# A change to a kernel

A Trainium2 kernel in raw Bass. Each change is traced through the code before it is run; then its result is given, and at the end why.

## The inputs

From the reference program:

~~~python
D_MODEL = 1024
BATCH = 1
SEQ = 256
DEPTH = 2
N_A_LAYERS = DEPTH // 2
N_B_LAYERS = DEPTH - N_A_LAYERS
RMS_EPS = 1e-6
RET_HEADS = D_MODEL // 256
RET_QK_DIM = D_MODEL // RET_HEADS
RET_V_DIM = 2 * D_MODEL // RET_HEADS
RET_IN_WIDTH = 6 * D_MODEL
RET_CHUNK = 128
RET_ROT_BASE = 10000.0
GN_EPS = 1e-6
ATT_HEADS = 16
ATT_HEAD_DIM = D_MODEL // ATT_HEADS
DIL_GROUPS = ((128, 1), (512, 4), (2048, 16))
N_GROUPS = 3
ATT_BLOCK = 128
ROPE_THETA = 500000.0
ROPE_DIMS = ATT_HEAD_DIM // 4
Q_WIDTH = N_GROUPS * ATT_HEADS * ATT_HEAD_DIM
D_FF = 2816
CONV_WIDTH = 3
MEM_LEN = 256
EPS = 1e-6
GLA_HEADS = 4
GLA_DV = 96
GLA_DK = 48
GLA_QK = GLA_HEADS * GLA_DK
GLA_WIDTH = GLA_HEADS * GLA_DV
GLA_GATE_RANK = 16
GLA_TAU = 16.0
GLA_CHUNK = 64
CONV_WIDTH_2 = 256
CONV_K = 3
MLA_HEADS = 6
MLA_NOPE = 64
MLA_ROPE = 32
MLA_V = 64
MLA_Q_RANK = 256
MLA_KV_RANK = 256
MLA_WIDTH = MLA_HEADS * MLA_V
ROPE_BASE = 10000.0
Q_BLOCK = 128
D_MIX = GLA_WIDTH + CONV_WIDTH_2 + MLA_WIDTH
def setup_inputs(seed=0):
    out = dict(first_inputs(seed))
    for name, value in second_inputs(seed + 1).items():
        if name != "x":
            out[name + "_2"] = value
    return out
def setup_inputs(seed=0):
    import zlib
    import numpy as np
    out = dict(_drawn_inputs(seed))
    spreads = {}
    factors = {'kv_norm': 3.264,
     'norm_ffn_post': 2.89,
     'ffn_conv_b': 2.833,
     'norm_mix_2': 4.492,
     'gla_b_gate_2': 44.078,
     'gla_norm_2': 64.0,
     'mla_q_norm_2': 8.0,
     'mla_kv_norm_2': 8.0,
     'norm_xattn_2': 29.041,
     'norm_mem_2': 27.652,
     'norm_final_2': 7.945}
    for name, (base, spread) in spreads.items():
        noise = np.random.default_rng([zlib.crc32(name.encode()), seed]).standard_normal(out[name].shape)
        drawn = base * np.exp(spread * noise) if base else spread * noise
        out[name] = __import__('jax').numpy.asarray(drawn.astype(out[name].dtype))
    for name, factor in factors.items():
        out[name] = (out[name] * factor).astype(out[name].dtype)
    return out
~~~

## The kernel

This version passes the check below. Parts that the changes do not touch are left out, as marked.

~~~python
from contextlib import ExitStack
import numpy as np
import concourse.bass as bass
from concourse import mybir
ALU = mybir.AluOpType
ACT = mybir.ActivationFunctionType
F32 = mybir.dt.float32
F32R = mybir.dt.float32r
I32 = mybir.dt.int32
AX_X = mybir.AxisListType.X
P = 128
SEQ = 256
# ... lines 13 to 51 left out
def weight_blocks():
    r = np.arange
    blocks = []
    for h in range(RET_HEADS):
        blocks.append(("block", "ret_w_in", 0, np.concatenate([r(RET_QK) + h * RET_QK, r(RET_QK) + D + h * RET_QK]), r(KD)))
        blocks.append(("block", "ret_w_in", 0, r(RET_V) + 2 * D + h * RET_V, r(KD)))
        blocks.append(("block", "ret_w_in", 0, r(RET_V) + 4 * D + h * RET_V, r(KD)))
    blocks.append(("out", "ret_w_out", 0, r(D), r(RET_KT)))
    def ffn(layer):
        for j in range(UPS):
            cols = np.concatenate([r(P) + (2 * j + u) * P + half * D_FF for u in range(2) for half in range(2)])
            blocks.append(("block", "ffn_w_up", layer, cols, r(KD)))
# ... lines 64 to 68 left out
    for b in range(PAIRS):
        cols = np.concatenate([r(ATT_HD) + g * gw + (2 * b + h) * ATT_HD for h in range(2) for g in range(NG)])
        blocks.append(("block", "att_w_kv", None, cols, r(KD)))
        blocks.append(("block", "att_w_kv", None, cols + NG * gw, r(KD)))
        blocks.append(("block", "att_w_q", 0, cols, r(KD)))
# ... lines 74 to 78 left out
    for l in range(DEPTH):
        blocks.append(("block", "mem_wk_2", l, mem, r(KD)))
        for cols in (part(9, 10), part(0, 1, 3), part(2)):
            blocks.append(("block", "w_in_2", l, cols, r(KD)))
        for u in range(2):
            blocks.append(("block", "mla_w_uq_2", l, r(3 * MQK) + u * 3 * MQK, r(2)))
        for u in range(2):
            blocks.append(("block", "mla_w_ukv_2", l, r(3 * P) + u * 3 * P, r(2)))
        for cols in (part(11, 12), part(4), pairs(5, 7), pairs(6, 8)):
            blocks.append(("block", "w_in_2", l, cols, r(KD)))
        blocks.append(("out", "w_out_2", l, r(D), np.array(MIX_TILES)))
        for n in ("mem_wv_2", "mem_wq_2"):
            blocks.append(("block", n, l, mem, r(KD)))
        blocks.append(("out", "mem_wo_2", l, r(D), r(MEM_H)))
    return blocks
def chunk_plan():
    chunks, starts, at = [], [], 0
    for kind, name, layer, cols, ks in weight_blocks():
        step = 4 if kind == "block" else 2
# ... lines 98 to 111 left out
def shape_tables():
# ... lines 113 to 115 left out
    ident = np.eye(P, dtype=f)
# ... lines 117 to 140 left out
    after = (same & (tok[:, None] > tok[None, :])).astype(f)
    inv = (f(1.0) / (f(10000.0) ** (np.arange(0, MROPE, 2, dtype=f) / f(MROPE)))).astype(f)
    sec = np.concatenate(causal + [upto, after, np.broadcast_to(inv, (P, MROPE // 2))], axis=1)
    return ident, np.ascontiguousarray(ret), np.ascontiguousarray(dil), np.ascontiguousarray(sec)
def hybrid_stack(nc, x_in, wstream, cols_in, rows_in, gate_in, mem_in, pos_in, ident_in, ret_in, dil_in, sec_in, out):
    chunks, starts, _ = chunk_plan()
# ... lines 147 to 149 left out
    with ctx:
        def sb(name, shape, dt=F32):
            return ctx.enter_context(nc.sbuf_tensor(name, shape, dt))
        def sem(name):
            return ctx.enter_context(nc.semaphore(name))
# ... lines 155 to 163 left out
        ident = sb("ident", [P, P])
# ... lines 165 to 185 left out
        pair = ctx.enter_context(nc.psum_tensor("pair", [P, 2, 2, 512], F32))
        bank = ctx.enter_context(nc.psum_tensor("bank", [P, 4, 512], F32))
# ... lines 188 to 242 left out
        upto, after = tables[:, 384:512], tables[:, 512:640]
# ... lines 244 to 263 left out
        drained_a = [sem(f"drained_by_act{i}") for i in range(2)]
        drained_v = [sem(f"drained_by_dve{i}") for i in range(2)]
# ... lines 266 to 272 left out
        dve_step, act_step = sem("dve_step"), sem("act_step")
# ... lines 274 to 279 left out
        max_ready, exp_done, p_turned = sem("max_ready"), sem("exp_done"), sem("p_turned")
        pt_act, pt_dve, head_done = sem("pt_by_act"), sem("pt_by_dve"), sem("head_done")
# ... lines 282 to 289 left out
        o_turned, o_split = sem("o_turned"), sem("o_split")
        conv_lo, gate_ready = sem("conv_lo"), sem("gate_ready")
        stored = sem("stored")
        class Walk:
            def __init__(self):
                self.chunk = self.block = 0
                self.n = {}
                self.by = [{"a": 0, "v": 0}, {"a": 0, "v": 0}]
# ... lines 298 to 302 left out
            def next_block(self, reader):
                p = self.block % 2
                before = dict(self.by[p])
                self.block += 1
                self.by[p][reader] += 1
                return p, self.by[p][reader], before
# ... lines 309 to 315 left out
        block = ctx.enter_context(nc.Block())
        @block.sync
        def _(sp):
# ... lines 319 to 341 left out
        @block.gpsimd
        def _(pool):
# ... lines 344 to 370 left out
            for _ in range(RET_HEADS):
# ... lines 372 to 386 left out
            pool.wait_ge(max_ready, ATT_HEADS)
# ... lines 388 to 396 left out
            for l in range(DEPTH):
# ... lines 398 to 400 left out
                pool.wait_ge(max_ready, mla_at(l) + 4)
# ... lines 402 to 419 left out
                if l + 1 < DEPTH:
                    pool.wait_ge(head_done, ATT_HEADS + (l + 1) * MLA_H)
# ... lines 422 to 426 left out
        @block.tensor
        def _(pe):
# ... lines 429 to 433 left out
            def begin_block(reader):
                p, _, before = w.next_block(reader)
                if before["a"]:
                    pe.wait_ge(drained_a[p], before["a"])
                if before["v"]:
                    pe.wait_ge(drained_v[p], before["v"])
# ... lines 440 to 444 left out
            def tokens(reader, hi, lo, k0=0, lhs_ready=None, between=(), tile=in_order):
# ... lines 446 to 451 left out
                while k < left:
# ... lines 453 to 455 left out
                    for s in range(len(ks)):
                        if lhs_ready is not None and s % 2 == 0:
                            lhs_ready(k, k + 2)
                        sl = slice(s * wd, (s + 1) * wd)
                        for t in range(NT):
                            mm = product(pair[:, p, t, 0:wd], tile(hi[:, k0 + k, :], t), tile(lo[:, k0 + k, :], t),
                                         whi[:, slot, sl], wlo[:, slot, sl], k == 0, k == left - 1)
                        k += 1
                        if s == len(ks) - 1:
                            mm.then_inc(chunk_used, 1)
                        if s % 2 and between:
                            between.pop(0)()
                    w.chunk += 1
            def features(reader, hi, lo, k0=0, lhs_ready=None, between=()):
                p = begin_block(reader)
                between = list(between)
                for k in range(0, KD, 4):
                    c = w.chunk
                    pe.wait_ge(lo_ready, c + 1)
                    slot = c % RING
                    for s in range(4):
                        if lhs_ready is not None and s % 2 == 0:
                            lhs_ready(k + s, k + s + 2)
                        for f in range(4):
                            sl = slice(s * 512 + f * P, s * 512 + (f + 1) * P)
                            kk = k0 + k + s
                            mm = product(pair[:, p, f // 2, (f % 2) * SEQ:(f % 2 + 1) * SEQ],
                                         whi[:, slot, sl], wlo[:, slot, sl], hi[:, kk, :], lo[:, kk, :],
                                         k + s == 0 and f % 2 == 0, k + s == KD - 1)
                        if s == 3:
                            mm.then_inc(chunk_used, 1)
                        if s % 2 and between:
                            between.pop(0)()
                    w.chunk += 1
            def to_model(hi, lo, tiles, first, last, into=None, between=()):
                between = list(between)
                c = w.chunk
                pe.wait_ge(lo_ready, c + 1)
                slot = c % RING
                if into is None:
                    into = [bank[:, 2 * t:2 * t + 2, :] for t in range(NT)]
                todo = [(s, nb, t) for s in range(len(tiles)) for nb in range(2) for t in range(NT)]
                if last:
                    todo.sort(key=lambda i: (i[2], i[2] * i[1]))
                for i, (s, nb, t) in enumerate(todo):
                    k = tiles[s]
                    sl = slice(s * D + nb * 512, s * D + (nb + 1) * 512)
                    tk = slice(t * P, (t + 1) * P)
                    mm = product(into[t][:, nb, :], hi[:, k, tk], lo[:, k, tk], whi[:, slot, sl],
                                 wlo[:, slot, sl], first and s == 0, last and s == len(tiles) - 1)
                    if last and i in (len(todo) // 2 - 1, 3 * len(todo) // 4 - 1):
                        mm.then_inc(half_summed, 1)
                    if i == len(todo) - 1:
                        mm.then_inc(chunk_used, 1)
                    if (i + 1) % 4 == 0 and between:
                        between.pop(0)()
                w.chunk += 1
            sums_read = []
            def summed_in_pairs():
                into, sums_read[:] = [], []
                for t in range(NT):
                    p = begin_block("v")
                    into.append(pair[:, p, :, :])
                    sums_read.append((drained_v[p], w.by[p]["v"]))
                return into
            def nothing():
                pass
            def turn(src, ks, dst):
                for i, k in enumerate(ks):
                    for t in range(NT):
                        o = dst[:, (i * NT + t) * P:(i * NT + t + 1) * P]
                        mm = pe.transpose(o, src[:, t, k * P:(k + 1) * P], ident[:, :])
                mm.then_inc(turned, 1)
            def loaded(t, k):
                if k == 0:
                    pe.wait_ge(x_in_sem[t], 16)
            def added(t, k):
                if t and k == 0:
                    pe.wait_ge(x_half, w.up("x_half"))
                elif k == 0 or t and k == KD // 2:
                    pe.wait_ge(x_ready, w.up("x"))
            def summed(t, k):
                if t and k == 0:
# ... lines 539 to 554 stand in the diff
                if half == 0:
                    pe.wait_ge(mem_normed, NT * (l + 1))
                for g in range(2):
                    for i in range(2):
                        k = 4 * half + 2 * g + i
                        for t in range(NT):
                            mm = pe.transpose(pair[:, p, g, (i * NT + t) * P:(i * NT + t + 1) * P],
                                              memx[l][:, t, k * P:(k + 1) * P], ident[:, :])
                    mm.then_inc(mem_turned, 1)
            def spread_rows():
                pe.wait_ge(x_rstd_ready, w.up("x_rstd", NT))
                for t in range(NT):
                    mm = pe.matmul(bank[:, 0, t * P:(t + 1) * P], x_rstd[:, t:t + 1].to_broadcast([P, P]), ident[:, :], start=True, stop=True)
                mm.then_inc(rstd_spread, 1)
                w.up("spread")
            def spread_phases():
                pe.wait_ge(q_lo, 2)
                pe.wait_ge(x_rstd_ready, w.up("x_rstd", NT))
                phase = ident[:, :].rearrange("p (j t) -> p j t", t=NT)
                for t in range(NT):
                    rows = slice(t * P // NT, (t + 1) * P // NT)
                    for f in range(NT):
                        mm = pe.matmul(bank[rows, 0, f:f + 1], phase[:, :, f], x_rstd[:, t:t + 1], start=True, stop=True)
                mm.then_inc(rstd_spread, 1)
                w.up("spread")
            pe.wait_ge(consts_in, 32)
            ready = turn_rows(loaded)
            def ret_scores(h):
                q, k = r_qk[h % 2][:, 0, :], r_qk[h % 2][:, 1, :]
                pe.wait_ge(rotated, 2 * (h + 1))
                if h:
                    pe.wait_ge(turned_lo, w.at("turn"))
                for kt in range(NT):
                    n = SEQ - kt * P
                    for d in range(2):
                        mm = pe.matmul(bank[:, 0, kt * SEQ:kt * SEQ + n], k[:, d * SEQ + kt * P:d * SEQ + (kt + 1) * P],
                                       q[:, d * SEQ + kt * P:(d + 1) * SEQ], start=d == 0, stop=d == 1)
                mm.then_inc(scored, 1)
            def ret_mix(h):
                pe.wait_ge(masked, 2 * (h + 1))
                pe.wait_ge(drained_a[r_vpair[h][0]], r_vpair[h][1])
                if h:
                    pe.wait_ge(z_ready, h)
                v = r_v[h % 2]
                pe.matmul(bank[:, 1, :], r_sc[:, 0:P], v[:, 0, :], start=True, stop=True)
                pe.matmul(bank[:, 2, :], r_sc[:, P:2 * P], v[:, 0, :], start=True, stop=False)
                pe.matmul(bank[:, 2, :], r_sc[:, 2 * P:3 * P], v[:, 1, :], start=False, stop=True).then_inc(mixed, 1)
            def ret_turn(h):
                pe.wait_ge(z_ready, h + 1)
                turn(r_z, (0, 1), bank[:, 3, :])
                turn(r_z, (2, 3), bank[:, 0, :])
                w.up("turn", 2)
            r_vpair = {}
            for h in range(RET_HEADS):
                features("v", ahi, alo, lhs_ready=ready, between=() if h else [spread_rows])
                if h:
                    ret_scores(h - 1)
                tokens("a", ahi, alo)
                p = (w.block - 1) % 2
                r_vpair[h] = (p, w.by[p]["a"])
                if h:
                    ret_mix(h - 1)
                tokens("a", ahi, alo)
                if h:
                    ret_turn(h - 1)
            into = summed_in_pairs()
            base = w.at("turn") - 2 * (RET_HEADS - 1)
            last = RET_HEADS - 1
            follow = {0: lambda: ret_scores(last), 1: lambda: ret_mix(last), 3: lambda: ret_turn(last)}
            for i in range(RET_KT // 2):
                pe.wait_ge(turned_lo, base + i + 1)
# ... lines 626 to 632 stand in the diff
                        features("v", ahi, alo, lhs_ready=ready if j == 0 else None, between=() if j else [spread_rows])
                    if j == 1:
                        pe.wait_ge(turned_lo, w.at("turn"))
                    if l and j == MEM_AT:
                        mem_turn(0, 0)
                    if j:
                        i = j - 1
                        pe.wait_ge(gv_lo, base + i + 1)
                        to_model(bhi, blo, (2 * (i % 4), 2 * (i % 4) + 1), i == 0, i == UPS - 1)
                    if l and j == MEM_AT:
                        mem_turn(0, 1)
                w.up("gv", UPS)
            ffn(0)
            def dil_turn(b):
                pe.wait_ge(roped, 4 * (b + 1))
                if b:
                    pe.wait_ge(pt_act, 2 * b)
                    pe.wait_ge(pt_dve, 2 * b)
                for r in range(3):
                    for i in range(2):
                        src, tile = (d_k, 2 * r + i) if 2 * r + i < 3 else (d_q, 2 * r + i - 3)
                        for t in range(NT):
                            mm = pe.transpose(bank[:, r, (i * NT + t) * P:(i * NT + t + 1) * P],
                                              src[:, t, tile * P:(tile + 1) * P], ident[:, :])
                    mm.then_inc(qk_turned, 1)
            def spot(g, qt):
                if g == 1:
                    return 2 * 512 + qt * P
                return qt * 512 + (0 if g == 0 else DIL_KEYS[0])
            flat = bank[:, 0:3, :].rearrange("p a b -> p (a b)")
            def dil_scores(b, h):
                if h == 0:
                    pe.wait_ge(qk_out, 3 * (b + 1))
                else:
                    pe.wait_ge(pt_act, 2 * b + 1)
                    pe.wait_ge(pt_dve, 2 * b + 1)
                for qt in range(NT):
                    for g in range(NG):
                        i = h * NG + g
                        rows = slice((i % 2) * ATT_HD, (i % 2 + 1) * ATT_HD)
                        n = DIL_KEYS[g]
                        k0 = 0 if n == SEQ else qt * P
# ... lines 675 to 693 stand in the diff
                    for a, (g, kt) in enumerate(todo):
                        i = h * NG + g
                        at = qt * DIL_W + a * P
# ... lines 697 to 711 stand in the diff
                if b == 0:
                    at[3] = spread_phases
                if b:
                    c = b - 1
                    at[2] = lambda c=c: dil_turn(c)
                    at[4] = lambda c=c: dil_scores(c, 0)
                    at[7] = lambda c=c: dil_pturn(c, 0)
                    at[9] = lambda c=c: (dil_mix(c, 0), dil_scores(c, 1))
                if b >= 2:
                    at[0] = lambda c=b - 2: dil_pturn(c, 1)
                    at[2] = lambda c=b - 2: (dil_mix(c, 1), dil_turn(c + 1))
                    at[5] = lambda c=b - 2: dil_oturn(c)
                steps = [at[i] for i in range(12)]
                tokens("a", bhi, blo, lhs_ready=ready if b == 0 else None, between=steps[0:4], tile=by_phase)
                tokens("a", bhi, blo, between=steps[4:8], tile=by_phase)
                p = (w.block - 1) % 2
                d_vpair[b] = (p, w.by[p]["a"])
                if b == 0:
                    pe.wait_ge(q_lo, KD)
                tokens("a", ahi, alo, between=steps[8:12], tile=by_phase)
            c = PAIRS - 1
# ... lines 733 to 739 stand in the diff
            ffn(1)
            def drained(reader):
                p = (w.block - 1) % 2
                return ({"a": drained_a, "v": drained_v}[reader][p], w.by[p][reader])
            for l in range(DEPTH):
                ready = []
                def turn_first():
                    if l == 0:
                        pe.wait_ge(post_ready, 2 * (1 + 3))
                    ready.append(turn_rows(summed if l else added))
                features("a", bhi, blo, k0=KD, between=[nothing, nothing, turn_first])
                ready = ready[0]
                tokens("v", ahi, alo, lhs_ready=ready, between=[spread_rows])
                pe.wait_ge(spread_out, w.at("spread"))
                cn_done = drained("v")
                tokens("a", ahi, alo)
                gqk_done = drained("a")
                pe.wait_ge(*cn_done)
                turn(m_cn, (0, 1), bank[:, 0, :])
                turn(m_cn, (2, 3), bank[:, 1, :])
                cn_turned = w.up("turn", 2)
                ga, gd = 7 * l, 14 * l
                def gla_rank():
                    pe.wait_ge(*gqk_done)
                    for t in range(NT):
                        mm = pe.transpose(bank[0:GLA_RANK, 2, t * P:(t + 1) * P], m_gqk[:, t, 2 * GQK:2 * GQK + GLA_RANK], ident[:, :])
                    mm.then_inc(gla_pe, 1)
                def gla_logits():
                    pe.wait_ge(gla_act, ga + 1)
                    for t in range(NT):
                        mm = pe.matmul(bank[:, 3, t * GQK:(t + 1) * GQK], g_lr[0:GLA_RANK + 1, t * P:(t + 1) * P],
                                       wgate[:, l * GQK:(l + 1) * GQK], start=True, stop=True)
                    mm.then_inc(gla_pe, 1)
                def gla_sums():
                    pe.wait_ge(gla_dve, gd + 2)
                    for t in range(NT):
                        pe.matmul(bank[:, 0, t * GQK:(t + 1) * GQK], upto, g_la[:, t, :], start=True, stop=True)
                        mm = pe.matmul(bank[:, 1, t * GQK:(t + 1) * GQK], after, g_la[:, t, :], start=True, stop=True)
                    for h in range(GLA_H):
                        for i, c in enumerate((1, 2)):
                            rows = slice((c % 2) * GLA_C, (c % 2 + 1) * GLA_C)
                            mm = pe.matmul(bank[0:GLA_DK, 3 - i, h:h + 1], g_la[rows, c // 2, h * GLA_DK:(h + 1) * GLA_DK],
                                           ones[rows, :], start=True, stop=True)
                    mm.then_inc(gla_pe, 1)
                def gla_turn():
                    pe.wait_ge(gla_act, ga + 5)
                    pe.wait_ge(gla_dve, gd + 5)
                    for s, src in enumerate((g_E1, g_E2)):
                        for h in range(GLA_H):
                            for t in range(NT):
                                at = ((h % 2) * NT + t) * P
                                mm = pe.transpose(bank[0:GLA_DK, 2 * s + h // 2, at:at + P],
                                                  src[:, t, h * GLA_DK:(h + 1) * GLA_DK], ident[:, :])
                    mm.then_inc(gla_pe, 1)
                def gla_scores():
                    pe.wait_ge(gla_act, ga + 6)
                    pe.wait_ge(gla_dve, gd + 6)
                    for h in range(GLA_H):
                        for t in range(NT):
                            i = h * NT + t
                            mm = pe.matmul(bank[:, i // 4, (i % 4) * P:(i % 4 + 1) * P], g_kT[0:GLA_DK, h, t * P:(t + 1) * P],
                                           g_qT[0:GLA_DK, h, t * P:(t + 1) * P], start=True, stop=True)
                    mm.then_inc(gla_pe, 1)
                    pe.wait_ge(*gv_done)
                    for c in range(NCHUNK - 1):
                        if c == 2:
                            pe.wait_ge(gla_dve, gd + 7)
                        rows = slice((c % 2) * GLA_C, (c % 2 + 1) * GLA_C)
                        for h in range(GLA_H):
                            mm = pe.matmul(bank[0:GLA_DK, (2, 3, 0)[c], h * GLA_DV:(h + 1) * GLA_DV],
                                           g_E3[rows, c // 2, h * GLA_DK:(h + 1) * GLA_DK],
                                           m_gv[rows, c // 2, h * GLA_DV:(h + 1) * GLA_DV], start=True, stop=True)
                    mm.then_inc(gla_pe, 1)
                def gla_outputs():
                    pe.wait_ge(gla_dve, gd + 11)
                    for t in range(NT):
                        for h in range(GLA_H):
                            o = bank[:, 1 + t, h * GLA_DV:(h + 1) * GLA_DV]
                            mm = pe.matmul(o, g_A[:, h * NT + t, :], m_gv[:, t, h * GLA_DV:(h + 1) * GLA_DV],
                                           start=True, stop=True, skip_group_check=True)
# ... lines 820 to 826 left out
                def mla_turn(h):
                    if h == 0:
                        pe.wait_ge(roped, 4 * PAIRS + 4 * (l + 1))
                    for s, src in enumerate((m_q, m_k)):
                        for t in range(NT):
                            mm = pe.transpose(bank[0:MQK, 0, (s * NT + t) * P:(s * NT + t + 1) * P], src[:, t, h, :], ident[:, :])
# ... lines 833 to 840 left out
                def mla_pturn(h):
                    pe.wait_ge(exp_done, 2 * (mla_at(l) + h + 1))
                    for a in range(3):
                        mm = pe.transpose(bank[:, 2, a * P:(a + 1) * P], m_p[h % 2][:, a * P:(a + 1) * P], ident[:, :])
                    mm.then_inc(p_turned, 1)
                def mla_mix(h):
                    pe.wait_ge(pt_act, mla_at(l) + h + 1)
                    if h:
                        pe.wait_ge(head_done, ATT_HEADS + l * MLA_H + h)
# ... lines 850 to 874 left out
                pe.wait_ge(head_done, ATT_HEADS + (l + 1) * MLA_H)
# ... lines 876 to 886 left out
                ready = []
                tokens("a", bhi, blo, k0=KD, between=[nothing, nothing, lambda: ready.append(turn_rows(summed))])
                w.up("x_rstd", NT)
                v_done = drained("a")
                ready = ready[0]
# ... lines 892 to 900 left out
                def mem_pturn(h):
# ... lines 902 to 904 left out
                    for m in range(2):
                        for t in range(NT):
                            mm = pe.transpose(bank[:, 2, (m * NT + t) * P:(m * NT + t + 1) * P],
                                              e_p[h % 2][:, t, m * P:(m + 1) * P], ident[:, :])
# ... lines 909 to 918 left out
                for half in range(2):
                    for i in range(2):
                        c = w.chunk + i
                        pe.wait_ge(lo_ready, c + 1)
                        for s in range(4):
                            k = 4 * i + s
                            if half == 0 and s % 2 == 0:
                                ready(k, k + 2)
                            for f in range(2):
                                sl = slice(s * 512 + (2 * half + f) * P, s * 512 + (2 * half + f + 1) * P)
                                mm = product(pair[:, p_q, half, f * SEQ:(f + 1) * SEQ], whi[:, c % RING, sl], wlo[:, c % RING, sl],
# ... lines 930 to 961 left out
        @block.scalar
        def _(act):
            w = Walk()
            act.wait_ge(pool_init, 3)
            act.dma_start(ident[:, :], ident_in).then_inc(consts_in, 16)
# ... lines 967 to 976 left out
            def used(k):
                for _ in range(k):
# ... lines 979 to 990 left out
            def added(t):
                act.wait_ge(x_ready, w.up("x"))
            def post_squares(in_pairs=False):
                first, last = (pair[:, w.next_block("v")[0], :, :] if in_pairs else bank[:, 2 * t:2 * t + 2, :] for t in range(NT))
# ... lines 995 to 1002 left out
            def turn_out(dst, tiles, gain, src=None):
                g = w.up("turn") - 1
                act.wait_ge(turned, g + 1)
                for i, k in enumerate(tiles):
                    for hi, gcol in zip(dst, gain):
                        mm = act.activation(hi[0][:, hi[1] + k, :], src[:, i * SEQ:(i + 1) * SEQ], ACT.Copy,
                                            scale=1.0 if gcol is None else cols[:, gcol + k:gcol + k + 1])
                mm.then_inc(turned_hi, 1)
            def rows_out(dst, gain):
                for g in range(KD // 2):
                    turn_out(dst, (2 * g, 2 * g + 1), gain, bank[:, g, :])
            def read_block(dst, cs=None, func=ACT.Copy, scale=None):
                p, n, _ = w.next_block("a")
                wd = 512 if cs is None else cs
                if scale is None:
                    ins = act.activation(dst, pair[:, p, :, 0:wd], func)
                else:
                    for t in range(NT):
                        ins = act.activation(dst[:, t, :], pair[:, p, t, 0:wd], func, scale=scale[:, t:t + 1])
                ins.then_inc(drained_a[p], 1)
# ... lines 1023 to 1064 left out
            def mem_out(l, half):
                p, n, _ = w.next_block("v")
                for g in range(2):
                    act.wait_ge(mem_turned, w.up("mem"))
                    for i in range(2):
                        k = 4 * half + 2 * g + i
                        gc = COLS["norm_mem_2"] + l * KD + k
                        ins = act.activation(bhi[:, KD + k, :], pair[:, p, g, i * SEQ:(i + 1) * SEQ], ACT.Copy, scale=cols[:, gc:gc + 1])
                    ins.then_inc(mem_hi, 1)
            def ffn(l):
                rows_out([(ahi, 0)], [COLS["norm_ffn_pre"] + l * KD])
                row_squares(added)
                fc = COLS["ffn_conv"] + l * FF_TILES * 4
                for j in range(UPS):
# ... lines 1079 to 1085 left out
                    p, n, _ = w.next_block("v")
                    e = w.up("ff")
                    act.wait_ge(drained_v[p], n)
# ... lines 1089 to 1123 left out
            row_squares(added)
# ... lines 1125 to 1128 left out
            def dil_exp(b, h):
                n = 2 * b + h
                act.wait_ge(max_ready, n + 1)
# ... lines 1132 to 1180 left out
            def summed(t):
                if t == 1:
                    w.chunk += 1
                p, n, _ = w.next_block("v")
                act.wait_ge(drained_v[p], n)
            for l in range(DEPTH):
                row_squares(added if l == 0 else summed)
# ... lines 1188 to 1192 left out
                p, n, _ = w.next_block("a")
                act.activation(e_kT.rearrange("p (a b) m -> p a (b m)", a=2), pair[:, p, :, :], ACT.Copy).then_inc(drained_a[p], 1)
# ... lines 1195 to 1200 left out
                p, n, _ = w.next_block("v")
                for s in range(2):
                    for t in range(NT):
                        i = s * NT + t
                        sl = slice(s * RANK, (s + 1) * RANK)
                        act.activation(m_cn[:, t, sl], pair[:, p, t, sl], ACT.Square, scale=x_rstd[:, t:t + 1], accum_out=sq_sum[:, i:i + 1]).then_inc(ssq_ready, 1)
# ... lines 1207 to 1232 left out
                p, n, _ = w.next_block("a")
                kv = pair[:, p, :, 0:3 * P].rearrange("p t (h d) -> p t h d", h=3)
                for t in range(NT):
                    act.activation(m_k[:, t, 0:3, 0:NOPE], kv[:, t, :, 0:NOPE], ACT.Copy).then_inc(act_step, 1)
                for t in range(NT):
                    ins = act.activation(m_v[:, t, 0:3 * MV].rearrange("p (h d) -> p h d", h=3), kv[:, t, :, NOPE:P], ACT.Copy)
                    ins.then_inc(drained_a[p] if t == NT - 1 else act_step, 1)
# ... lines 1240 to 1257 left out
                p, n, _ = w.next_block("a")
                for t in range(NT):
                    act.activation(m_kr[:, t, :], pair[:, p, t, 0:MROPE], ACT.Copy, scale=x_rstd[:, t:t + 1]).then_inc(act_step, 1)
                for t in range(NT):
                    ins = act.activation(m_sgm[:, t, :], pair[:, p, t, MROPE:MROPE + MLA_W], ACT.Silu, scale=x_rstd[:, t:t + 1])
                ins.then_inc(drained_a[p], 1)
# ... lines 1264 to 1270 left out
                def mla(g):
# ... lines 1272 to 1278 left out
                    if 0 <= g - 1 < MLA_H:
                        h = g - 1
                        act.wait_ge(max_ready, mla_at(l) + h + 1)
# ... lines 1282 to 1284 left out
                def mix_out(g):
                    tiles, gains = mix_tiles[g]
                    act.wait_ge(turned, w.up("turn"))
                    for i in range(2):
                        ins = act.activation(bhi[:, tiles[i], :], bank[:, g, i * SEQ:(i + 1) * SEQ], ACT.Copy,
                                             scale=1.0 if gains[i] is None else cols[:, gains[i]:gains[i] + 1])
# ... lines 1291 to 1295 left out
                for g in range(1, 9, 2):
# ... lines 1297 to 1302 left out
                    if g == 3:
                        p, n, _ = w.next_block("v")
                        act.activation(c_c, pair[:, p, :, 0:SEQ], ACT.Copy).then_inc(conv_act, 1)
# ... lines 1306 to 1308 left out
                p, n, _ = w.next_block("v")
# ... lines 1310 to 1312 left out
                act.wait_ge(drained_v[p], n)
# ... lines 1314 to 1323 left out
                p, n, _ = w.next_block("a")
                act.activation(e_v, pair[:, p, :, :], ACT.Copy).then_inc(drained_a[p], 1)
                catch_up()
                p, n, _ = w.next_block("a")
# ... lines 1328 to 1330 left out
                act.activation(e_q[:, 0, :], pair[:, p, 0, :], ACT.Copy).then_inc(qh_out, 1)
                def mem_exp(h):
                    n = eb_pt(l) + h
                    act.wait_ge(max_ready, n + 1)
# ... lines 1335 to 1350 left out
                act.activation(e_q[:, 1, :], pair[:, p, 1, :], ACT.Copy).then_inc(drained_a[p], 1)
# ... lines 1352 to 1363 left out
        @block.vector
        def _(dve):
# ... lines 1366 to 1374 left out
            def used(k):
                for _ in range(k):
# ... lines 1377 to 1387 left out
            def low_half(lo, src, hi, gcol):
                if gcol is None:
                    return dve.tensor_tensor(lo, src, hi.bitcast(F32), ALU.subtract)
                return dve.scalar_tensor_tensor(lo, src, cols[:, gcol:gcol + 1], hi.bitcast(F32), ALU.mult, ALU.subtract)
            def turn_out(dst, tiles, gain, src):
                dve.wait_ge(turned_hi, w.up("turn"))
                for i, k in enumerate(tiles):
                    for (hi, lo, k0), gcol in zip(dst, gain):
                        ins = low_half(lo[:, k0 + k, :], src[:, i * SEQ:(i + 1) * SEQ], hi[:, k0 + k, :],
                                       None if gcol is None else gcol + k)
                ins.then_inc(turned_lo, 1)
            def rows_out(dst, gain):
                for g in range(KD // 2):
                    turn_out(dst, (2 * g, 2 * g + 1), gain, bank[:, g, :])
            def add_post(in_pairs=False):
# ... lines 1403 to 1407 left out
                for t in range(NT):
                    if in_pairs:
                        p, n, _ = w.next_block("v")
                        sums.append(pair[:, p, :, :])
                        done.append((drained_v[p], n))
# ... lines 1413 to 1433 left out
            def add_product():
                xh = x[:, :, :].rearrange("p t (n c) -> p t n c", n=2)
                p, n, _ = w.next_block("v")
                dve.wait_ge(half_summed, w.up("half"))
                dve.tensor_tensor(xh[:, 0, :, :], xh[:, 0, :, :], pair[:, p, :, :], ALU.add).then_inc(drained_v[p], 1)
                p, n, _ = w.next_block("v")
                dve.wait_ge(half_summed, w.up("half"))
                dve.tensor_tensor(xh[:, 1, 0, :], xh[:, 1, 0, :], pair[:, p, 0, :], ALU.add).then_inc(x_half, 1)
# ... lines 1442 to 1444 left out
                dve.tensor_tensor(xh[:, 1, 1, :], xh[:, 1, 1, :], pair[:, p, 1, :], ALU.add).then_inc(drained_v[p], 1)
# ... lines 1446 to 1448 left out
            def mem_out(l, half):
                p, n, _ = w.next_block("v")
                for g in range(2):
                    dve.wait_ge(mem_hi, w.up("mem"))
                    for i in range(2):
                        k = 4 * half + 2 * g + i
                        ins = low_half(blo[:, KD + k, :], pair[:, p, g, i * SEQ:(i + 1) * SEQ], bhi[:, KD + k, :], COLS["norm_mem_2"] + l * KD + k)
                ins.then_inc(drained_v[p], 1)
# ... lines 1457 to 1459 left out
            def rotate(h):
                p, n, _ = w.next_block("v")
                if h >= 2:
                    dve.wait_ge(scored, h - 1)
                for b in range(2):
                    dve.tensor_tensor(r_c[:, b, :], pair[:, p, b, :], rcos, ALU.mult).then_inc(dve_step, 1)
                    ins = dve.tensor_tensor(r_s[:, b, :], pair[:, p, b, :], rsin, ALU.mult)
                    ins.then_inc(dve_step if b == 0 else drained_v[p], 1)
                dve.wait_ge(dve_step, w.up("step", 3))
                dve.wait_ge(drained_v[p], n)
# ... lines 1470 to 1478 left out
            def ret_norm(h, g_at):
# ... lines 1480 to 1493 left out
                dve.wait_ge(drained_a[g_at[0]], g_at[1])
# ... lines 1495 to 1501 left out
            for h in range(RET_HEADS):
# ... lines 1503 to 1516 left out
                p, n, _ = w.next_block("a")
# ... lines 1518 to 1548 left out
            def ffn(l):
                rows_out([(ahi, alo, 0)], [COLS["norm_ffn_pre"] + l * KD])
                fc = COLS["ffn_conv"] + l * FF_TILES * 4
                for j in range(UPS):
# ... lines 1553 to 1557 left out
                    p, n, _ = w.next_block("v")
# ... lines 1559 to 1562 left out
                    dve.tensor_tensor(ug.rearrange("p u (h s) -> p (u h) s", h=2), pair[:, p, :, :].rearrange("p u (h s) -> p (u h) s", h=2),
                                      rstd_row[:, :].unsqueeze(1).to_broadcast([P, 4, SEQ]), ALU.mult).then_inc(drained_v[p], 1)
# ... lines 1565 to 1595 left out
            def rope(buf, p, n):
                v = buf.rearrange("p t (i d) -> p (t i) d", d=ATT_HD)
                dve.wait_ge(drained_a[p], n)
# ... lines 1599 to 1604 left out
            flat = bank[:, 0:3, :].rearrange("p a b -> p (a b)")
            def softmax_max(src, mask, dst, parts, scale, n, prior):
# ... lines 1607 to 1611 left out
                for more, qt, s, m in parts:
                    if more and qt == 0:
                        dve.wait_ge(dve_step, w.at("step"))
                    dve.tensor_tensor_reduce(dst[:, m], src[:, s], mask[:, m], 1.0, mx[:, qt:qt + 1] if more else -3.0e38,
# ... lines 1616 to 1618 left out
                dve.tensor_scalar(nmx, mx, -scale, None, ALU.mult).then_inc(max_ready, 1)
            def dil_max(b, h):
                n = 2 * b + h
                w2 = DIL_KEYS[0] + DIL_KEYS[2]
                softmax_max(flat, d_mask, d_p[n % 2], ((False, 0, slice(0, w2), slice(0, w2)), (False, 1, slice(512, 512 + w2), slice(DIL_W, DIL_W + w2)),
                             (True, 0, slice(1024, 1024 + P), slice(w2, DIL_W)), (True, 1, slice(1024 + P, 1024 + 2 * P), slice(DIL_W + w2, 2 * DIL_W))),
                            ATT_HD ** -0.5, n, n - 1 if n >= 2 else 0)
            def dil_pt(b, h):
# ... lines 1627 to 1630 left out
                dve.tensor_copy(d_pt[n % 2][:, DIL_W:2 * DIL_W], flat[:, 512:512 + DIL_W]).then_inc(pt_dve, 1)
            def dil_out(b, h):
# ... lines 1633 to 1635 left out
                for t in range(NT):
                    ins = dve.tensor_scalar(d_o[:, t, (2 * b + h) * ATT_HD:(2 * b + h + 1) * ATT_HD],
                                            bank[:, 3, t * ATT_HD:(t + 1) * ATT_HD], rden[:, t:t + 1], None, ALU.mult)
                    ins.then_inc(head_done if t == NT - 1 else dve_step, 1)
# ... lines 1640 to 1648 left out
            for b in range(PAIRS):
# ... lines 1650 to 1656 left out
                p, n, _ = w.next_block("a")
# ... lines 1658 to 1672 left out
                p, n, _ = w.next_block("a")
# ... lines 1674 to 1692 left out
            for l in range(DEPTH):
# ... lines 1694 to 1703 left out
                p, n, _ = w.next_block("v")
                w.up("ssq", 2 * NT)
                dve.wait_ge(rstd_ready, w.up("rstd"))
                for s in range(2):
                    for t in range(NT):
                        i = s * NT + t
                        sl = slice(s * RANK, (s + 1) * RANK)
                        ins = dve.tensor_scalar(m_cn[:, t, sl], pair[:, p, t, sl], rstd[:, i:i + 1], x_rstd[:, t:t + 1], ALU.mult, ALU.mult)
                ins.then_inc(drained_v[p], 1)
# ... lines 1713 to 1739 left out
                p, n, _ = w.next_block("v")
                kv = pair[:, p, :, 0:3 * P].rearrange("p t (h d) -> p t h d", h=3)
                for t in range(NT):
                    step(dve.tensor_copy(m_k[:, t, 3:6, 0:NOPE], kv[:, t, :, 0:NOPE]))
                for t in range(NT):
                    ins = dve.tensor_copy(m_v[:, t, 3 * MV:6 * MV].rearrange("p (h d) -> p h d", h=3), kv[:, t, :, NOPE:P])
                    ins.then_inc(drained_v[p] if t == NT - 1 else dve_step, 1)
# ... lines 1747 to 1755 left out
                for b in p_q:
                    dve.wait_ge(drained_a[b[0]], b[1])
# ... lines 1758 to 1793 left out
                dve.wait_ge(drained_a[p_kr[0]], p_kr[1])
# ... lines 1795 to 1806 left out
                p_sgg, n_sgg = (w.block - 1) % 2, w.by[(w.block - 1) % 2]["a"]
# ... lines 1808 to 1814 left out
                def gla_gate():
# ... lines 1816 to 1821 left out
                    dve.wait_ge(drained_a[p_sgg], n_sgg)
                    dve.tensor_tensor(go, go, m_sgg, ALU.mult).then_inc(z_ready, 1)
                def mla(g):
                    if 0 <= g - 3 < MLA_H:
                        h = g - 3
                        dve.wait_ge(mixed, RET_HEADS + mla_at(l) + h + 1)
                        for t in range(NT):
# ... lines 1829 to 1831 left out
                            ins.then_inc(head_done if t == NT - 1 else dve_step, 1)
                        dve.wait_ge(dve_step, w.up("step"))
                    if 0 <= g - 2 < MLA_H:
                        dve.wait_ge(exp_done, 2 * (mla_at(l) + g - 1))
                        if g - 3 >= 0:
                            dve.wait_ge(head_done, ATT_HEADS + l * MLA_H + g - 2)
# ... lines 1838 to 1850 left out
                for g in range(1, 9, 2):
# ... lines 1852 to 1862 left out
                    if g == 3:
                        p, n, _ = w.next_block("v")
                        dve.wait_ge(conv_act, l + 1)
                        dve.tensor_tensor(c_u, c_c, pair[:, p, :, SEQ:2 * SEQ], ALU.mult).then_inc(drained_v[p], 1)
# ... lines 1867 to 1869 left out
                p, n, _ = w.next_block("v")
                dve.wait_ge(spread_out, w.up("spread"))
                dve.tensor_tensor(c_bg.rearrange("p f (h s) -> p (f h) s", h=2), pair[:, p, :, :].rearrange("p f (h s) -> p (f h) s", h=2),
                                  rstd_row[:, :].unsqueeze(1).to_broadcast([P, 4, SEQ]), ALU.mult).then_inc(drained_v[p], 1)
# ... lines 1874 to 1892 left out
                def mem_max(h):
# ... lines 1894 to 1897 left out
                    dve.tensor_tensor(nmx, mx, q_nscale, ALU.mult).then_inc(max_ready, 1)
# ... lines 1899 to 1931 left out
def kernel(**inputs):
# ... lines 1933 to 1937 left out
    for (name, layer, cs, ks), at in zip(chunks, starts):
        m = a[name] if layer is None else a[name][layer]
# ... lines 1940 to 1952 left out
    ident, ret, dil, sec = shape_tables()
    arrays = {"x_d": a["x"][0], "wstream_d": stream, "cols_d": cols, "rows_d": rows, "gate_d": gate, "mem_d": a["mem_2"][0],
              "pos_d": a["positions_2"].reshape(NT, P).T, "ident_d": ident, "ret_d": ret, "dil_d": dil, "sec_d": sec}
# ... lines 1956 to 1962 left out
~~~

## The check

Each version is built for the chip and then run in the instruction-level simulator with its race detector on. The run must end, and the outputs must be finite and agree with the reference within bounds. A version can fail by a data race, a semaphore race, a deadlock, NaN or inf, wrong values, a read of memory that it has not written, or a refusal by the build. The simulator fills memory that was never written with NaN and refuses most reads of bytes that still belong to an earlier tile.

## Change 1, to the kernel above

~~~diff
--- before.py
+++ after.py
@@ -539,16 +539,30 @@
                     pe.wait_ge(x_half, w.up("x_half"))
                 elif k == 0 or t and k == KD // 2:
                     pe.wait_ge(*sums_read[t])
-            def turn_rows(x_there):
+            def keep_warm(dst, n):
+                for _ in range(n):
+                    pe.transpose(dst, ident[:, :], ident[:, :])
+            def next_pair():
+                p = w.block % 2
+                if w.by[p]["a"]:
+                    pe.wait_ge(drained_a[p], w.by[p]["a"])
+                if w.by[p]["v"]:
+                    pe.wait_ge(drained_v[p], w.by[p]["v"])
+                return pair[:, p, 0, 0:P]
+            def turn_rows(x_there, filler=(0, 0, 0), dst=None):
                 base = w.at("turn")
                 for t in range(NT):
                     for k in range(KD):
+                        if k == 0 and filler[t]:
+                            keep_warm(bank[:, 0, t * P:(t + 1) * P] if dst is None else dst, filler[t])
                         x_there(t, k)
                         mm = pe.transpose(bank[:, k // 2, (k % 2 * NT + t) * P:(k % 2 * NT + t + 1) * P],
                                           x[:, t, k * P:(k + 1) * P], ident[:, :])
                         if t == NT - 1 and k % 2:
                             mm.then_inc(turned, 1)
                 w.up("turn", KD // 2)
+                if filler[2]:
+                    keep_warm(next_pair(), filler[2])
                 return lambda a, b: pe.wait_ge(turned_lo, base + (b + 1) // 2)
             def mem_turn(l, half):
                 p = begin_block("v")
@@ -626,7 +640,7 @@
                 to_model(bhi, blo, (2 * i, 2 * i + 1), i == 0, i == RET_KT // 2 - 1, into)
                 follow.get(i, nothing)()
             def ffn(l):
-                ready = turn_rows(added)
+                ready = turn_rows(added, ((12, 5, 10) if l else (15, 6, 10)))
                 base = w.at("gv")
                 for j in range(UPS + 1):
                     if j < UPS:
@@ -675,19 +689,23 @@
                         mm = pe.matmul(flat[:, spot(g, qt):spot(g, qt) + n], d_t[rows, 3 + i // 2, qt * P:(qt + 1) * P],
                                        d_t[rows, i // 2, k0:k0 + n], start=True, stop=True)
                 mm.then_inc(scored, 1)
-            def dil_pturn(b, h):
+            def dil_pturn(b, h, filler=0):
                 n = 2 * b + h
+                if filler:
+                    pe.wait_ge(max_ready, n + 1)
+                    keep_warm(flat[:, 0:P], filler)
                 pe.wait_ge(exp_done, 2 * (n + 1))
                 for s in range(0, NT * DIL_W, P):
                     mm = pe.transpose(flat[:, s:s + P], d_p[n % 2][:, s:s + P], ident[:, :])
                 mm.then_inc(p_turned, 1)
-            def dil_mix(b, h):
+            def dil_mix(b, h, filler=0):
                 n = 2 * b + h
+                if n:
+                    pe.wait_ge(head_done, n)
+                keep_warm(bank[:, 3, 0:P], filler)
                 pe.wait_ge(pt_act, n + 1)
                 pe.wait_ge(pt_dve, n + 1)
                 pe.wait_ge(drained_a[d_vpair[b][0]], d_vpair[b][1])
-                if n:
-                    pe.wait_ge(head_done, n)
                 pt, v = d_pt[n % 2], d_v[b % 2]
                 for qt in range(NT):
                     todo = [(g, kt) for g in ORDER for kt in (range(NT) if DIL_KEYS[g] == SEQ else (qt,))]
@@ -697,15 +715,18 @@
                         mm = pe.matmul(bank[:, 3, qt * ATT_HD:(qt + 1) * ATT_HD], pt[:, at:at + P],
                                        v[:, kt, i * ATT_HD:(i + 1) * ATT_HD], start=a == 0, stop=a == len(todo) - 1)
                 mm.then_inc(mixed, 1)
-            def dil_oturn(b):
-                pe.wait_ge(head_done, 2 * (b + 1))
+            def dil_oturn(b, filler=0):
                 if b:
                     pe.wait_ge(o_split, b)
+                keep_warm(bank[:, 3, 2 * P:3 * P], filler)
+                pe.wait_ge(head_done, 2 * (b + 1))
                 for t in range(NT):
                     mm = pe.transpose(bank[:, 3, (2 + t) * P:(3 + t) * P], d_o[:, t, b * P:(b + 1) * P], ident[:, :])
                 mm.then_inc(o_turned, 1)
+            aside = next_pair()
+            keep_warm(aside, 14)
             pe.wait_ge(post_ready, 1 + 3)
-            ready = turn_rows(added)
+            ready = turn_rows(added, (6, 0, 10), aside)
             d_vpair = {}
             for b in range(PAIRS):
                 at = {i: nothing for i in range(12)}
@@ -733,7 +754,8 @@
             dil_pturn(c - 1, 1)
             into = summed_in_pairs()
             steps = [lambda: (dil_mix(c - 1, 1), dil_turn(c)), lambda: dil_scores(c, 0), lambda: dil_oturn(c - 1), lambda: dil_pturn(c, 0),
-                     lambda: (dil_mix(c, 0), dil_scores(c, 1)), lambda: (dil_pturn(c, 1), dil_mix(c, 1), dil_oturn(c))]
+                     lambda: (dil_mix(c, 0, 8), dil_scores(c, 1)),
+                     lambda: (dil_pturn(c, 1, 6), dil_mix(c, 1, 8), dil_oturn(c, 6), keep_warm(flat[:, 0:P], 9))]
             for i in range(KD // 2):
                 pe.wait_ge(o_split, 2 * (i + 1))
                 to_model(bhi, blo, (KD + 2 * i, KD + 2 * i + 1), i == 0, i == KD // 2 - 1, into, steps[2 * i:2 * i + 2])
~~~

### Trace

1. The diff, hunk by hunk; all edits are in the TensorE block.
- Hunk 1: adds `keep_warm` (fp32 transposes of `ident` into a [128,128] PSUM slice, no semaphore), `next_pair` (waits on `drained_a[p]`, `drained_v[p]`, returns `pair[:, p, 0, 0:P]`), and filler arguments to `turn_rows`: targets `bank[:, 0, t*P:(t+1)*P]` or `dst`, then `next_pair()`.
- Hunk 2: `ffn` passes fillers (15, 6, 10) for l=0 and (12, 5, 10) for l=1.
- Hunk 3: `dil_pturn` filler into `flat[:, 0:P]` after `max_ready`; `dil_mix` moves the `head_done` wait up, filler into `bank[:, 3, 0:P]`.
- Hunk 4: `dil_oturn` swaps `o_split` and `head_done` waits, filler into `bank[:, 3, 2P:3P]`; 14 fillers into `aside`; `turn_rows(added, (6, 0, 10), aside)`.
- Hunk 5: fillers 8, 6, 8, 6 in the tail steps and 9 into `flat[:, 0:P]`.

2. Operands and counts. Source and identity are SBUF fp32, output is PSUM, 128 columns inside one bank. `ident` is loaded before `pe.wait_ge(consts_in, 32)`. No increment is added or removed, `next_pair` does not advance `w.block`, and every moved wait keeps its value. The Trainium skill, "PSUM — Partial Sum Buffer", states that matmuls start and complete in program order, so PE-to-PE overwrites are ordered, different row tiles apart. It also states that two engines on one bank and quadrant at once collide, even at disjoint columns. Each filler is therefore tested per bank.

3. `ffn(0)`, t=0: 15 fillers into bank 0, columns 0:128, before `added(0, 0)`. The retention output sums go to `into = summed_in_pairs()`, so bank 0 does not hold them. Who last read bank 0? `ret_turn(last)` writes `turn(r_z, (2, 3), bank[:, 0, :])` at i=3, read by the two `turn_out` functions. With RET_KT/2 = 8 chunks, base = at("turn") − 6; before the loop at("turn") = 4 + 6 = 10, so base = 4. The last trip waits `turned_lo >= 4 + 7 + 1 = 12`, which counts all 12 turns. DVE's `turn_out` waits `turned_hi` first, so ScalarE's reads are behind it too. Bank 0 is free at that point.

4. t=1 fillers go into bank 0, columns 128:256. The real output for k=0 is column (0·2+t)·128: t=0 gives 0:128, t=1 gives 128:256. The filler lands where the t=1, k=0 transpose writes next, and leaves t=0's data in place. No reader is released until `turned` at t=1, k=1. Nothing accumulates here, so cleared written-bits do no harm.

5. `filler[2]`: 10 transposes into `next_pair()`, bank `pair[p, 0]`. It makes the same waits that `begin_block` makes for the next block, since `before = dict(self.by[p])` with p = `w.block % 2`. In `ffn(0)` and `ffn(1)` the pair p holds the t=0 sums; its `drained_v` count includes the block from `summed_in_pairs`. Whether ScalarE's `post_squares` read precedes that increment is in lines left out; `added` waits for `x_ready` before this filler, and x is formed from those sums. The next block starts with `k + s == 0 and f % 2 == 0` as its first flag and overwrites the filler.

6. `aside` after `ffn(0)`. The down projection accumulates in `bank[:, 2t:2t+2]`, and the 14 + 6 fillers go to the pair instead. The pair's last user is a `features("v", ...)` block, whose DVE read carries `.then_inc(drained_v[p], 1)`; ScalarE waits on `drained_v[p]` and the printed lines show no pair read there. `mem_turn` runs only for l=1. Between `aside` and the later fillers `w.block` is unchanged, so the same waits hold. filler[1] = 0 adds nothing.

7. `ffn(1)`, t=0: 12 fillers into bank 0 before `added`. The attention output sums are in pairs. The last users of banks 0 and 1, fillers apart, are `dil_pturn(c, 1)` and the `pt` copies. `dil_mix(c, 1)` waits `pt_act`, `pt_dve >= 16` (c=7, n=15). The same waits stand before the 9 fillers into `flat[:, 0:P]` in hunk 5. Both groups come after the last reads of bank 0.

8. `dil_pturn(7, 1, 6)`: n=15, wait `max_ready >= 16`, then writes `flat[:, 0:128]`, where `spot(0, 0) = 0` holds scores. Does the exponential still read those scores? `softmax_max` runs `tensor_tensor_reduce(dst[:, m], src[:, s], mask[:, m], ...)` with dst = `d_p[n % 2]` in SBUF: the masked scores leave PSUM there. The line `tensor_scalar(nmx, mx, -scale, ...).then_inc(max_ready, 1)` depends on `mx` from those reduces; the wait between them is in lines 1616 to 1618, left out. The body of `dil_exp` is left out as well; the printed destination `d_p` is what `dil_pturn` later reads, which fits an in-place exponential on SBUF. Ordering matters: does ScalarE read bank 0 for another purpose then? Its `pt` copy for n=14 is behind `pt_act >= 2b+1 = 15` in `dil_scores(7, 1)`.

9. `dil_mix` fillers into bank 3, columns 0:128, after `head_done >= n`. `dil_out` for head n−1 reads `bank[:, 3, t*64:(t+1)*64]`; t=1 increments `head_done`, t=0 increments `dve_step` and precedes it on the FIFO vector queue. The other reader of bank 3 is the split of `dil_oturn`'s output at columns 256:512. For `dil_mix(7, 0, 8)` (steps[4], i=2): `dil_oturn(6)` raised `o_turned` to 7 at i=1, and the loop head waits `o_split >= 2·3 = 6` only. Can the seventh split still be reading bank 3? The address ranges are disjoint (0:128 against 256:512), but the bank is shared. The filler's own wait is `head_done >= 14`, already met for `dil_oturn(6)`. Between them stands `dil_pturn(7, 0)` with `exp_done >= 30`, raised by ScalarE. Where the split sits in the ScalarE and DVE programs relative to that exponential is left out. The old `pt_act`, `pt_dve >= 15` waits covered the real matmuls; the filler now runs ahead of them. This stays open.

10. `dil_mix(7, 1, 8)`: `head_done >= 15` comes from DVE after `dil_out(7, 0)`; the real mix n=14 already wrote bank 3 earlier, so the seventh split adds nothing new. The real matmuls open with `start=a == 0` and cover 0:64 and 64:128.

11. `dil_oturn(7, 6)`: waits `o_split >= 7`, then writes bank 3, columns 256:384, ahead of `head_done >= 16`. The previous content there is released by `o_split`. But `dil_mix(7, 1)` has just raised `mixed`, and `dil_out(7, 1)` reads bank 3, columns 0:128, until `head_done` reaches 16. The six fillers follow the last mix matmul directly and have no wait on that read; the DVE read is released by `mixed` alone. PE write and DVE read of bank 3, all four quadrants, are unordered on every schedule. By the rule of step 2 disjoint columns do not separate them: a PSUM bank conflict. The wait that closed it was `head_done >= 2*(b+1)`, now placed after the filler.

12. Weighing. Steps 3 to 7 close on printed waits. Step 11 is an unordered PE write against a DVE read of bank 3, shown by printed lines and present on every schedule; steps 8 and 9 come earlier but rest on unseen lines and rank below it. Values stay right, since the bytes are disjoint and overwritten. The forecast is a data race reported as a bank conflict; a pass would follow only if the detector compared bytes alone.

Verdict before the run: it fails with a data race (chance of passing: 30 in 100).

### Result

The version failed with a data race.

~~~text
PsumBankConflict: PSUM bank conflict (core 0): PE WRITE(bank) and the earlier DVE READ(bank) both use PSUM bank 7, partitions 0-31, and nothing orders them: the earlier instruction is DVE instruction #588 and engine PE is only synchronized with DVE instructions through #586.
Prior Instruction I-11961 : DVE TensorTensor wait:S[dve_step]>=186 out=[dt.float32r@blo_set+3584:[[4096, 128], [1, 2], [2, 128]]] in=[dt.float32@bank_set+1792:[[2048, 128], [1, 256]], dt.float32@bhi_set+3584:[[4096, 128], [1, 2], [2, 128]]] op=AluOpType.subtract  update:S[o_split]++1
Current Instruction I-5104 :  PE Matmult wait:S[head_done]>=14 out=[dt.float32@bank_set+1536:[[2048, 128], [1, 128]]] in=[dt.float32@ident_set:[[128, 128], [1, 128]], dt.float32@ident_set:[[128, 128], [1, 128]]] start_tensor_calc=True stop_tensor_calc=True is_transpose=True tile_size=(128, 128) tile_position=(0, 0) 
~~~

## Trying a fix

Step 9 left this place open; step 11 names another. The PE instruction waits `head_done` >= 14 and writes `bank_set+1536`, so it is the first filler of `dil_mix(7, 0, 8)`, in bank 3. The DVE read starts at `bank_set+1792`, column 256, and `bhi_set+3584` is tile 14 = KD + 6: the split of `dil_oturn(6)`, which raises `o_split` to 7. PE has waited only for `o_split >= 6`, and the line `keep_warm(bank[:, 3, 0:P], filler)` now runs ahead of `pt_dve >= 15`, which likely ordered it. The filler needs `o_split >= b`; waiting for the copies instead would empty the gap it fills. Step 11's slip needs mending too: the fillers of `dil_oturn(7, 6)` precede `head_done >= 16`, while bank 0 is already free there.

~~~diff
--- before.py
+++ after.py
@@ -703,4 +703,6 @@
                 if n:
                     pe.wait_ge(head_done, n)
+                if filler:
+                    pe.wait_ge(o_split, b)
                 keep_warm(bank[:, 3, 0:P], filler)
                 pe.wait_ge(pt_act, n + 1)
@@ -719,5 +721,5 @@
                 if b:
                     pe.wait_ge(o_split, b)
-                keep_warm(bank[:, 3, 2 * P:3 * P], filler)
+                keep_warm(flat[:, 0:P], filler)
                 pe.wait_ge(head_done, 2 * (b + 1))
                 for t in range(NT):
~~~

Both tail calls of `dil_mix` with a filler now wait `o_split >= 7`, which the DVE read in the message raises; `dil_oturn(6)` precedes them, so a deadlock is unlikely. The fillers of `dil_oturn(7, 6)` follow `pt_act` and `pt_dve` >= 16 and leave bank 3 alone until `head_done >= 16`. No increment changes. The remaining risk is a reader in left-out lines, of bank 0 after `max_ready >= 16` or of the pair behind `next_pair()`, which the first fault hid. Chance of passing: 84 in 100.

The patched version passed the check.

The run passed: no conflict is reported at the filler of `dil_mix(7, 0, 8)`, or at the fillers left in place in `dil_pturn` and behind `next_pair()`. The patch cures the fault; it was not run on a chip. It gives up starting those eight fillers before the seventh split has read bank 3. Moving the `dil_oturn` filler to bank 0 was not tested alone, and no run reported the conflict of step 11. That the pair and bank 0 have no late reader rested on left-out lines.

## Why change 1 failed

The rule, from the Trainium skill, "PSUM — Partial Sum Buffer", and matched by the message: two engines collide per bank and quadrant, even at disjoint columns. The real mix matmuls write this bank in the passing kernel too, but behind `pt_act` and `pt_dve >= n + 1`; likely `pt_dve >= 15` follows the split in DVE's program (lines left out). By the same skill page, a chip would raise a collision error and could read wrong data if the accesses overlapped; not run.

The trace in hindsight. The forecast of a data race was right, but by a different cause: it rested on step 11, the `dil_oturn` filler ahead of `head_done >= 16`. That second fault was not reported by a run; the patched version removes it by moving that filler to bank 0. Step 9 named the reported pair with correct counts and left it open on left-out lines; the message settles it. Step 12 is false on two points. "Steps 3 to 7 close on printed waits": step 5 itself left the order of ScalarE's `post_squares` read to lines left out, and step 6 says only that the printed lines show no pair read by ScalarE. "Values stay right, since the bytes are disjoint": the skill page says colliding readers mostly get wrong data. Its ranking of step 9 below step 11 was a judgement that the run did not bear out, since step 9's conflict is met first. Steps 5 and 8 also rested on left-out lines; the patched version keeps both of their fillers and passed, so the check found no conflict there.

To carry over. When a filler matmul is placed ahead of existing waits, list every other engine's reads and writes of the same PSUM bank in the quadrants that the filler writes, whatever the columns. Check that a wait still ahead of the filler covers each earlier one, and that each later one is ordered after the filler. A wait on a value that the same engine already waited for earlier orders nothing new, unless the semaphore was cleared or lowered in between.
